# A change to a kernel

A Trainium2 kernel in raw Bass. Each change is traced through the code before it is run; then its result is given, and at the end why.

## The inputs

From the reference program:

~~~python
D_MODEL = 1024
BATCH = 1
SEQ = 1024
DEPTH = 1
DEC_BATCH = 1
DEC_SEQ = 1024
PAST_LEN = 128
N_RET_HEADS = 8
RET_QK_DIM = D_MODEL // 16
RET_V_DIM = D_MODEL // N_RET_HEADS
RET_QK = N_RET_HEADS * RET_QK_DIM
RET_V = N_RET_HEADS * RET_V_DIM
CHUNK = 128
ROPE_BASE = 10000.0
POOL_WINDOWS = (2, 4, 8, 16)
N_POOL_GROUPS = 4
POOL_WIDTH = D_MODEL // 2
POOL_GROUP_IN = POOL_WIDTH // N_POOL_GROUPS
POOL_GROUP_OUT = D_MODEL // N_POOL_GROUPS
D_FF = 128 * ((8 * D_MODEL // 3 + 127) // 128)
CONV_WIDTH = 3
N_MOD = 6
EPS = 1e-6
IN_WIDTH = 2 * RET_QK + 2 * RET_V + POOL_WIDTH + 2 * D_MODEL
IN_SPLITS = (RET_QK, 2 * RET_QK, 2 * RET_QK + RET_V, 2 * RET_QK + 2 * RET_V,
             2 * RET_QK + 2 * RET_V + POOL_WIDTH, 2 * RET_QK + 2 * RET_V + POOL_WIDTH + D_MODEL)
kernel_name = "gated_retention_pool_encoder"
_drawn_inputs = setup_inputs
def setup_inputs(seed: int = 0) -> dict:
    key = jax.random.key(seed)
    ks = jax.random.split(key, 24)
    f32 = jnp.float32
    nrm = lambda k, shape, scale: jax.random.normal(k, shape, f32) * scale
    base_logit = jnp.log(2.0 ** (5.0 + jnp.arange(N_RET_HEADS, dtype=f32)) - 1.0)
    return {
        "x_prompt": nrm(ks[0], (BATCH, SEQ, D_MODEL), 1.0),
        "x_sample": nrm(ks[1], (DEC_BATCH, DEC_SEQ, D_MODEL), 1.0),
        "c_prompt": nrm(ks[2], (BATCH, D_MODEL), 1.0),
        "c_sample": nrm(ks[3], (DEC_BATCH, D_MODEL), 1.0),
        "w_ada": nrm(ks[4], (DEPTH, D_MODEL, N_MOD * D_MODEL), D_MODEL ** -0.5),
        "b_ada": nrm(ks[5], (DEPTH, N_MOD * D_MODEL), 0.02),
        "g_mix": 1.0 + nrm(ks[6], (DEPTH, D_MODEL), 0.05),
        "w_in": nrm(ks[7], (DEPTH, D_MODEL, IN_WIDTH), D_MODEL ** -0.5),
        "ret_decay_f": base_logit[None, :] + nrm(ks[8], (DEPTH, N_RET_HEADS), 0.1),
        "ret_decay_b": base_logit[None, :] + nrm(ks[9], (DEPTH, N_RET_HEADS), 0.1),
        "ret_gn_gain": 1.0 + nrm(ks[10], (DEPTH, RET_V), 0.05),
        "w_pool_grp": nrm(ks[11], (DEPTH, N_POOL_GROUPS, POOL_GROUP_IN, POOL_GROUP_OUT), POOL_GROUP_IN ** -0.5),
        "pool_scale": 1.0 + nrm(ks[12], (DEPTH, D_MODEL), 0.1),
        "w_out": nrm(ks[13], (DEPTH, D_MODEL, D_MODEL), D_MODEL ** -0.5),
        "g_ffn": 1.0 + nrm(ks[14], (DEPTH, D_MODEL), 0.05),
        "w_up": nrm(ks[15], (DEPTH, D_MODEL, 2 * D_FF), D_MODEL ** -0.5),
        "conv_w": nrm(ks[16], (DEPTH, CONV_WIDTH, 2 * D_FF), CONV_WIDTH ** -0.5),
        "conv_b": nrm(ks[17], (DEPTH, 2 * D_FF), 0.02),
        "w_down": nrm(ks[18], (DEPTH, D_FF, D_MODEL), D_FF ** -0.5),
        "g_final": 1.0 + nrm(ks[19], (D_MODEL,), 0.05),
    }
def setup_inputs(seed=0):
    import zlib
    import numpy as np
    out = dict(_drawn_inputs(seed))
    spreads = {}
    factors = {'ret_gn_gain': 4.165, 'conv_b': 4.596}
    for name, (base, spread) in spreads.items():
        noise = np.random.default_rng([zlib.crc32(name.encode()), seed]).standard_normal(out[name].shape)
        drawn = base * np.exp(spread * noise) if base else spread * noise
        out[name] = __import__('jax').numpy.asarray(drawn.astype(out[name].dtype))
    for name, factor in factors.items():
        out[name] = (out[name] * factor).astype(out[name].dtype)
    return out
~~~

## The kernel

This version passes the check below. Parts that the changes do not touch are left out, as marked.

~~~python
import functools
import itertools
from contextlib import ExitStack
import numpy as np
import concourse.bass as bass
import concourse.mybir as mybir
F32 = mybir.dt.float32
F32R = mybir.dt.float32r
ACT = mybir.ActivationFunctionType
ALU = mybir.AluOpType
P = 128
D = 1024
S = 1024
KC = D // P
TT = S // P
HALF = 512
N_SEQ = 2
# ... lines 18 to 21 left out
FC = D_FF // P
CHUNK_PAIRS = FC // 2
POOL_W = 512
EPS = 1e-6
# ... lines 26 to 34 left out
C_ID = C_DIFN + P
# ... lines 36 to 40 left out
T_DK, T_DC, T_GAIN, T_PS, T_LGF, T_LGB, T_LGQ, T_POOL = 0, 4, 6, 8, 10, 12, 14, 16
T_BUILT = 16
T_ALL = T_BUILT + POOL_COLS
R_BADA, R_GMIX, R_GAIN, R_PS, R_GFFN, R_C, R_GFIN, R_ALL = 0, 48, 56, 64, 72, 80, 96, 104
ADA_RING = KC
ADA_COLS = 2 * D
# ... lines 47 to 51 left out
LATE_RING = 2
LATE_AT = ((0, 0, 0, 0, 2, 2), (2, 2, 2, 2, 2, 2), (2, 2, 2, 2, 2, 2), (2, 2, 0, 0, 0, 0))
OUT_UNIT_AT = (2, 4, 5)
KQ = KC // 2
SETS = FC
PRODUCTS = 7
# ... lines 58 to 62 left out
BANK_A, BANK_C = 2, 1
DOWN_BANK = (0, 2, 1, 3)
STEPS_DOWN = PRODUCTS * CHUNK_PAIRS
# ... lines 66 to 72 left out
RING = 8
OPEN_IN = (32, 32, 0, 0, 0, 0, 0, 0)
UP_LOADS = 4 * (SETS - 2)
LOADS = UP_LOADS + 2 * STEPS_DOWN
# ... lines 77 to 83 left out
NORM_AT = [m for m in range(3 * CHUNK_PAIRS + 7, STEPS_DOWN) if m % CHUNK_PAIRS not in (3, 4, 5, 6)][:20]
STAT_BANK, RSTD_BANK = (5, 1), (7, 3)
OUT_BANK = (2, 3, 0, 1)
OUT_STORED = PAIRS - 1
OUT_STEPS = PRODUCTS * PAIRS
OUT_LOADS = OUT_STEPS + PRODUCTS * OUT_STORED
# ... lines 90 to 95 stand in the diff
    TIMES = {"first": 1, "mix": PAIRS, "out": 1, "mid": 1, "ffn": 1, "swap": 1, "last": 1}
    def __init__(self, sem, setup=0, **per):
        self.sem, self.setup, self.per = sem, setup, per
    def at(self, where, n):
        region, seq, it = where
        base = self.setup + n
        for r, _ in self.ORDER[:self.ORDER.index((region, seq))]:
            base += sum(self.counts(r))
        return self.sem, base + sum(self.counts(region)[:it])
# ... lines 105 to 107 left out
STEPS = {
# ... lines 109 to 122 left out
SET_BANK = (0, 3, 0)
# ... lines 124 to 133 left out
def mix_slots():
    slots, before, held = {}, {}, {}
# ... lines 136 to 171 left out
    half = DK // 2
    inv = np.float32(10000.0) ** (-np.arange(half, dtype=np.float32) / np.float32(half))
    ang = np.arange(S, dtype=np.float32)[:, None] * inv[None, :].astype(np.float32)
    for col, f in ((C_COS, np.cos), (C_SIN, np.sin)):
# ... lines 176 to 193 left out
def encoder_program(nc, x, xt, vec, conv, w_ada, w_late, c_row, w_in, decay_f, decay_b, w_pool, w_out, w_up, w_down, consts, y):
    ctx = ExitStack()
    with ctx:
        def sb(name, shape, dt=F32, stack=ctx):
            return stack.enter_context(nc.sbuf_tensor(name, shape, dt))
        def sem(name):
            return ctx.enter_context(nc.semaphore(name))
        ps = ctx.enter_context(nc.psum_tensor("ps", [P, 4, 2 * HALF], F32))
        ps_row = ps[:, :, :].rearrange("p a b -> p (a b)")
        def at(name, kib, shape, dt=F32):
            return nc.alloc_sbuf_tensor_at(name, shape, dt, offset=FIXED + int(kib * 1024))
        cst = sb("cst", [P, C_ALL])
        ones = sb("ones", [P, P])
        vecT = sb("vecT", [P, R_ALL])
        convT = sb("convT", [P, 2 * FC, 4])
        modT = sb("modT", [P, N_SEQ, 48])
# ... lines 210 to 215 left out
        y_ms = sb("y_ms", [P, TT])
        y_rstd = sb("y_rstd", [P, TT])
# ... lines 218 to 223 left out
        ident = cst[:, C_ID:C_ID + P]
        xT = [at(f"xT{s}", (0, 112)[s], [P, KC, S]) for s in range(N_SEQ)]
# ... lines 226 to 281 left out
        y_sq = [[at(f"y_sq{s}_{half}", kib, [P, KC, HALF]) for half, kib in enumerate((180, (96, 0)[s]))]
                for s in range(N_SEQ)]
        y_diag = at("y_diag", 184, [P, S])
        y_row = at("y_row", 180, [P, S])
# ... lines 286 to 289 left out
        def tally(name, setup=0, **per):
            return Tally(sem(name), setup, **per)
# ... lines 292 to 344 left out
        t_hi = tally("t_hi_done", 0, mid=4)
        t_lo = tally("t_lo_done", 0, mid=4)
# ... lines 347 to 365 stand in the diff
        dec_done = tally("dec_done", 0, mix=2)
        wpool_in = tally("wpool_in", 0, mix=16)
# ... lines 368 to 395 left out
        ring_in = [tally(f"ring_in{r}", 0, mix=16 * sum((j + 6) % RING == r for j in range(MIX_LOADS)), out=16 * sum((j + 4) % RING == r for j in range(OUT_LOADS)),
                         ffn=OPEN_IN[r] + 16 * sum((j + 4) % RING == r for j in range(LOADS)))
# ... lines 398 to 416 left out
        a_lo = tally("a_lo_done", 0, out=OUT_STEPS, ffn=STEPS_DOWN)
        down_done = tally("down_done", 0, **{r: PRODUCTS * (n + 3) for r, n in STEPS_OF.items()})
        x_updated = tally("x_updated", 0, out=4 * PRODUCTS, ffn=4 * PRODUCTS)
# ... lines 420 to 524 left out
        def act_of(seq, m):
            return [act_ring[seq][:, m % ACT_RING, n, :] for n in range(2)]
        def bank_of_set(s):
# ... lines 528 to 537 stand in the diff
            return slice(n * HALF, (n + 1) * HALF)
        def slot_of(where, step):
            return place(where[0], step)[0]
        def filled(where, step):
            slot, turn = place(where[0], step)
            return full[slot].at(where, turn)
# ... lines 544 to 548 left out
        def sq_view(ap, n):
            return ap.rearrange("p (a b) -> p a b", a=n)
# ... lines 551 to 558 left out
        def _(sp):
            sp.dma_start(cst[:, C_ID:C_ID + P], consts[:, C_ID:C_ID + P]).then_inc(const_in, 16)
            sp.dma_start(vecT[:, :], vec).then_inc(vec_in, 16)
# ... lines 562 to 564 left out
            def early_tile(half, k):
                if half:
                    sp.wait_ge(ada_used, k + 1)
                cols = w_ada_v[:, k, 0:ADA_COLS].rearrange("p (a b) -> p a b", a=2)[:, :, half * HALF:(half + 1) * HALF]
# ... lines 569 to 716 left out
            def store_y(where, places, ready):
                seq = where[1]
                for half, d in places:
                    sp.wait_ge(*ready(half, d))
                    sp.dma_start(y[seq * D + d * P:seq * D + (d + 1) * P, half_of(half)],
                                 xT[seq][:, d, half_of(half)]).then_inc(y_out.sem, 16)
# ... lines 723 to 725 left out
            for seq in range(N_SEQ):
# ... lines 727 to 831 left out
                for j in range(LOADS):
# ... lines 833 to 836 left out
                    if seq == 0 and j == UP_LOADS + 40:
                        unit_store(CHUNK_PAIRS - 1)
                    if j % 8 == 4 and 12 <= j <= UP_LOADS + 4:
                        store_gated(where, (j - 12) // 8)
                    if j == UP_LOADS + 28:
# ... lines 842 to 853 stand in the diff
                pe.wait_ge(*mix_hi.at(where, q + 1))
                pe.wait_ge(*mix_lo.at(where, q + 1))
                return [mix_out(where[2], q)[:, n, :] for n in range(2)]
            def weight_piece(where, piece):
                q = PIECE_NO[piece]
                pe.wait_ge(*piece_hi.at(where, q + 1))
                pe.wait_ge(*piece_lo.at(where, q + 1))
                return [piece_slot(q)[:, n, :] for n in range(2)]
            def product(where, s, o):
                seq, w, i = where[1], weight_piece(where, ("set", s, o)), ORDER_UP[o]
                piece = PRODUCT_PIECE[i]
                bank = {0: bank_of_set(s), 1: BANK_A, 2: BANK_C, 3: BANK_C}.get(i, bank_of_set(s))
                for k in range(KQ):
                    high, low = hc_hi[seq][:, piece, k, :], hc_lo[seq][:, piece, k, :]
                    cols = slice(k * P, (k + 1) * P)
                    for n, (a, b) in enumerate(((w[0], high), (w[1], high), (w[0], low))):
                        ins = pe.matmul(ps_row[:, half_of(bank)], a[:, cols], b, start=i in (0, 1, 3) and k == 0 and n == 0,
                                        stop=k == KQ - 1 and n == 2, skip_group_check=True)
                ins.then_inc(product_done.sem, 1)
# ... lines 873 to 948 left out
            def opening_sets(where, mid):
                seq = where[1]
                def row(s, l, half, w, piece, piece_lo, k, passes, start, stop):
                    high, low = hc_hi[seq][:, piece, k, :], piece_lo[:, k, :]
                    cols = slice(k * P, (k + 1) * P)
# ... lines 954 to 976 left out
                def second_half(s, l, part, w, k):
                    piece, low = ((6, hc_hi[seq][:, 5, :, :]), (2, hc_lo[seq][:, 2, :, :]))[part]
# ... lines 979 to 992 left out
            def bank_free(where, n, j):
# ... lines 994 to 999 left out
                else:
                    pe.wait_ge(*x_updated.at(where, 4 * (n - 2) + j + 1))
# ... lines 1002 to 1008 stand in the diff
                    high, low = act_of(seq, m)
                    for j in range(4):
# ... lines 1011 to 1014 left out
                        bank = 4 * (n % 2) + DOWN_BANK[j]
                        for p, (a, b) in enumerate(((w[0], high), (w[1], high), (w[0], low))):
                            ins = pe.matmul(ps_row[:, half_of(bank)], a[:, j * P:(j + 1) * P], b,
                                            start=i in (0, 1, 3) and c == 0 and p == 0,
                                            stop=c == CHUNK_PAIRS - 1 and p == 2, skip_group_check=True)
                        if c == CHUNK_PAIRS - 1:
                            ins.then_inc(down_done.sem, 1)
                    if c < CHUNK_PAIRS - 1:
# ... lines 1023 to 1050 stand in the diff
                if half:
                    pe.wait_ge(*y_row_done.at(where, 1))
                pe.matmul(ps_row[:, half_of(Y_RSTD_BANK[where[0]])], ones[:, :], y_diag[:, half_of(half)],
                          start=True, stop=True).then_inc(y_spread.sem, 1)
            def turn(where, step, source):
                slot = slot_of(where, step)
                for t in range(TT):
                    ins = pe.transpose(ps[:, slot, t * P:(t + 1) * P], source(t), ident)
                ins.then_inc(full[slot].sem, 1)
            def spread_rstd(where, halves=(0, 1)):
                slot = slot_of(where, "R0")
                for b in halves:
                    pe.wait_ge(*diag_done.at(where, b + 1))
                    of_half = diag[1 if where[0] == "swap" else 0][:, b * HALF:(b + 1) * HALF]
                    pe.matmul(ps[:, slot, b * HALF:(b + 1) * HALF], ones[:, :], of_half,
                              start=True, stop=True).then_inc(full[slot].sem, 1)
# ... lines 1067 to 1093 left out
            def first_qkv(where, pre):
                count, seq = [0], where[1]
                def qkv_step(w, k, t):
                    slot = (1, 2, 3, 0)[t // 2]
# ... lines 1098 to 1245 left out
            for seq in range(N_SEQ):
                kT, tokb, kdp, merged, qT, qdT = mix_buffers[seq][:6]
                pre = ("swap", 0, 0) if seq else first
                for pr in range(PAIRS):
# ... lines 1250 to 1282 left out
                    def branch_b(h):
                        slot = slot_of(where, f"BB{h}")
# ... lines 1285 to 1324 left out
                for n in range(PRODUCTS):
                    out_product(("out", seq, 0), n)
                mid = ("mid", seq, 0)
                where = ("ffn", seq, 0)
                opening_sets(where, mid)
                for s in range(2, SETS):
                    ordinary_set(where, s)
# ... lines 1332 to 1339 stand in the diff
                _, seq, pr = where
                kind, n, o = mix_kind(pr, q)
# ... lines 1342 to 1347 left out
                act.activation(mix_out(pr, q)[:, 0, :], mix_raw(mix_load(pr, q)), ACT.Copy).then_inc(mix_hi.sem, 1)
# ... lines 1349 to 1352 left out
            def copy_qkv(where, o):
# ... lines 1354 to 1360 left out
                act.activation(dst, sq_view(ps[:, Q_SLOT[ORDER_UP[o]], :], 4), ACT.Copy).then_inc(q_copied.sem, 1)
            def copy_unit(where, s, o):
# ... lines 1363 to 1376 left out
                bank = BANK_C if o == 1 else SET_BANK[s]
# ... lines 1378 to 1452 left out
            def t_piece_high(where, n):
# ... lines 1454 to 1457 left out
                if seq and n == 0:
                    act.wait_ge(*y_stat.at(("swap", 0, 0), 2))
                elif seq and n == 1:
                    act.wait_ge(*y_out.at(("swap", 0, 0), 16 * 2 * KC))
                piece, source = t_source(seq, n)
                act.activation(piece[0], source, ACT.Copy).then_inc(h_hi.sem, 1)
            def square_x(where, t):
# ... lines 1465 to 1468 left out
                act.activation(x_spare[:, t % 2, :] if seq else x_tile(seq, t), x_tile(seq, t), ACT.Square,
                               scale=D ** -0.5, accum_out=x_ms[:, t:t + 1]).then_inc(x_squared.sem, 1)
            def load_x(seq, t):
                act.dma_start(x_tile(seq, t), x[seq * S + t * P:seq * S + (t + 1) * P, :]).then_inc(x_in[t].sem, 16)
            def load_turned(k):
                act.dma_start(xT[1][:, k, :], xt[D + k * P:D + (k + 1) * P, :]).then_inc(xt_in[k].sem, 16)
            def square_y(where, half, d):
                seq = where[1]
                act.wait_ge(*x_updated.at(("ffn", seq, 0), x_final(half, d)))
                n = d if half else (d + 4) % KC
                act.activation(y_sq[seq][half][:, n, :], xT[seq][:, d, half_of(half)], ACT.Square,
                               scale=D ** -0.5).then_inc(y_squared.sem, 1)
            def take_y_row(where, half):
# ... lines 1482 to 1490 stand in the diff
                               ps[:, slot_of(where, "R0"), half_of(half)], ACT.Copy).then_inc(rrow_done.sem, 1)
            def modulate_piece(where, seq, shift, scale, i):
                k, begin, end = pieces[where[0]][i]
                act.wait_ge(*tn_done.at(where, i + 1))
                a, b = modT[:, seq, scale + k:scale + k + 1], modT[:, seq, shift + k:shift + k + 1]
                at_k = xT[seq][:, k, begin:end]
                act.activation(h_plain(0, k, begin, end), wide(at_k, begin, end), ACT.Identity, bias=b, scale=a)
                act.activation(at_k, at_k, ACT.Identity, bias=b, scale=a).then_inc(hf_done.sem, 1)
            def piece_high(where, q):
# ... lines 1500 to 1512 left out
                act.activation(piece_slot(q)[:, 0, :], piece_raw(q), ACT.Copy).then_inc(piece_hi.sem, 1)
            def square_mid(mid, seq, half, d):
                n = d if half else (d + 4) % KC
                act.wait_ge(*x_updated.at(("out", seq, 0), x_final(half, d)))
                act.activation(sq[seq][n][:, half_of(half)], xT[seq][:, d, half_of(half)], ACT.Square,
                               scale=D ** -0.5).then_inc(sq_done.sem, 1)
# ... lines 1519 to 1645 left out
            for seq in range(N_SEQ):
# ... lines 1647 to 1799 left out
                for m in range(4, STEPS_DOWN):
# ... lines 1801 to 1820 left out
                    if n == 5 and 6 < c:
                        square_y(end, 0, c - 3)
                    if n == 6 and 4 <= c < 8:
                        square_y(end, 0, c - 4)
                    if seq == 1 and n == 2 and 4 <= c < 8:
                        square_y(end, 1, c - 4)
                if seq == 0:
# ... lines 1828 to 1838 stand in the diff
                _, seq, pr = where
                kind, n, o = mix_kind(pr, q)
# ... lines 1841 to 1847 left out
                if ORDER_UP[o] == 0:
                    pool.wait_ge(*ring_loaded(where, loads[1]))
                    pool.wait_ge(*ring_loaded(where, loads[2]))
                    pool.tensor_tensor(a21, a21, a22, ALU.add).then_inc(mix_summed.sem, 1)
# ... lines 1852 to 1861 left out
            def inverse_root(dst, src):
                return pool.tensor_tensor(dst, src, mhalf[:, 0:src.shape[1]], ALU.pow)
            def silu_of_rows(seq):
                rows = late_rows[seq][0][:, :]
                pool.wait_ge(sil_tanh, 2 + seq)
                pool.tensor_tensor(rows, rows, silu_row[seq][:, :], ALU.mult).then_inc(sil_rows, 1)
                pool.wait_ge(sil_rows, seq + 1)
                pool.tensor_tensor(silu_row[seq][:, :], silu_row[seq][:, :], rows, ALU.add).then_inc(sil_step, 1)
            def rstd_of_x(where):
                pool.wait_ge(*x_squared.at(where, TT))
                pool.tensor_scalar(x_ms[:, :], x_ms[:, :], EPS, None, ALU.add).then_inc(x_eps.sem, 1)
                pool.wait_ge(*x_eps.at(where, 1))
                inverse_root(rstd[:, :], x_ms[:, :]).then_inc(rstd_done.sem, 1)
            def add_squares(where, half, dst, other, n):
                pool.wait_ge(*squared(where, half, other))
                if n:
                    pool.wait_ge(*low_sums(where, half, n))
                a, b = (y_sq[where[1]][half][:, d, :] for d in (dst, other))
                pool.tensor_tensor(a, a, b, ALU.add).then_inc(y_low.sem, 1)
            def rstd_of_y(where, half):
                pool.wait_ge(*y_msq.at(where, half + 1))
                inverse_root(y_rstd[:, 4 * half:4 * half + 4],
                             y_ms[:, 4 * half:4 * half + 4]).then_inc(y_rstd_done.sem, 1)
            def squares_of_y(where, half, sums):
                for n, dst, other in sums:
# ... lines 1887 to 1895 stand in the diff
                pool.tensor_tensor(piece_slot(q)[:, 1, :], piece_raw(q), piece_slot(q)[:, 0, :].bitcast(F32),
                                   ALU.subtract).then_inc(piece_lo.sem, 1)
# ... lines 1898 to 1902 left out
                if ORDER_UP[o] == 0:
                    pool.wait_ge(*ring_loaded(where, before + 1))
                    pool.wait_ge(*ring_loaded(where, before + 2))
                    pool.tensor_tensor(a21, a21, a22, ALU.add).then_inc(up_sum.sem, 1)
# ... lines 1907 to 1916 left out
            def out_low(where, m):
                high, low = out_piece(m)
                pool.wait_ge(*out_hi.at(where, m + 1))
                pool.tensor_tensor(low, ring_slot(out_load_of(m)), high.bitcast(F32), ALU.subtract).then_inc(out_lo.sem, 1)
            def low_squares(mid, half, which=range(3)):
                before = sq_done.at(mid, 0 if half else 4)
                for n in which:
# ... lines 1924 to 1926 left out
                    dst, other = (sq[mid[1]][i][:, half_of(half)] for i in (0, n + 1))
# ... lines 1928 to 1939 left out
            for seq in range(N_SEQ):
# ... lines 1941 to 1947 left out
                for pr in range(PAIRS):
                    pair = ("mix", seq, pr)
                    for q in range((6 if seq else 4) if pr == 0 else 0, MIX_PIECES[pr]):
                        at_q = mix_kind(pr, q)
                        mix_low(pair, q)
                        if at_q in (("set", 1, 6), ("set", 2, 3)):
# ... lines 1954 to 1957 left out
                            inverse_root(grs[:, :], veps[:, :]).then_inc(grs_done.sem, 1)
# ... lines 1959 to 1968 left out
                for half in range(2):
                    pool.wait_ge(*msq_done.at(mid, half + 1))
                    inverse_root(rstd[:, 4 * half:4 * half + 4], msq[:, 4 * half:4 * half + 4]).then_inc(rstd_done.sem, 1)
# ... lines 1972 to 1979 left out
                for q in range(8, len(PIECES)):
                    piece_low(where, q)
                    m = q - OPEN_PIECES - UP_PIECES
                    if seq == 0 and m == 28:
                        rstd_of_x(end)
# ... lines 1985 to 1999 stand in the diff
            def step(ins):
                ins.then_inc(table_step, 1)
                steps[0] += 1
                dve.wait_ge(table_step, steps[0])
# ... lines 2004 to 2011 stand in the diff
                dve.tensor_tensor(sq_view(y_diag[:, half_of(half)], 4), ident.unsqueeze(1).to_broadcast([P, 4, P]),
                                  y_rstd[:, 4 * half:4 * half + 4].unsqueeze(2).to_broadcast([P, 4, P]),
# ... lines 2014 to 2029 stand in the diff
                    if b == 0 or where[0] != "swap":
                        dve.wait_ge(*rstd_done.at(where, b + 1))
                    dve.tensor_tensor(sq_view(dst[:, b * HALF:(b + 1) * HALF], 4), ident.unsqueeze(1).to_broadcast([P, 4, P]),
                                      rstd[:, 4 * b:4 * b + 4].unsqueeze(2).to_broadcast([P, 4, P]),
                                      ALU.mult).then_inc(diag_done.sem, 1)
            def norm_scale(where, seq, factor, i):
                k, begin, end = pieces[where[0]][i]
                dve.wait_ge(*xt_in[k].at(where, 16))
                at_k = xT[seq][:, k, begin:end]
                dve.tensor_tensor(at_k, at_k, factor[:, begin:end], ALU.mult).then_inc(tn_done.sem, 1)
            def norm_low(where, seq, i):
                k, begin, end = pieces[where[0]][i]
# ... lines 2042 to 2044 left out
                dve.tensor_tensor(h_plain(1, k, begin, end), wide(xT[seq][:, k, begin:end], begin, end),
                                  h_plain(0, k, begin, end).bitcast(F32), ALU.subtract).then_inc(hlo_done.sem, 1)
# ... lines 2047 to 2055 left out
            def square_sum(mid, seq, half, n):
                dst, other = (0, 4 + n) if half else ((4, 5), (4, 6), (4, 7), (0, 4))[n]
# ... lines 2058 to 2069 left out
            def mean_square(mid, half):
                dve.wait_ge(*stat_summed.at(mid, half + 1))
                col = STAT_BANK[half] * HALF
# ... lines 2073 to 2294 left out
            for seq in range(N_SEQ):
# ... lines 2296 to 2731 left out
                side_before(where, SETS - 1, 1)
                side_after(where, SETS - 1, 1)
# ... lines 2734 to 2739 stand in the diff
                    if 5 <= m < 9:
                        gated_sums(where, CHUNK_PAIRS - 1, (m - 5,))
                    if seq == 0 and 10 <= m < 14:
# ... lines 2743 to 2748 stand in the diff
                        i = NORM_AT.index(m)
                        if i == 0:
                            norm_scale(end, 1, rrow[1][:, :], 0)
                        elif i == 19:
                            norm_low(end, 1, 9)
                        elif i % 2:
# ... lines 2755 to 2770 stand in the diff
    from concourse.bass_utils import run_bass_kernel_spmd
    x = np.concatenate([np.asarray(x_prompt), np.asarray(x_sample)], 0).reshape(N_SEQ, S, D)
# ... lines 2773 to 2798 left out
~~~

## The check

Each version is built for the chip and then run in the instruction-level simulator with its race detector on. The run must end, and the outputs must be finite and agree with the reference within bounds. A version can fail by a data race, a semaphore race, a deadlock, NaN or inf, wrong values, a read of memory that it has not written, or a refusal by the build. The simulator fills memory that was never written with NaN and refuses most reads of bytes that still belong to an earlier tile.

## Change 1, to the kernel above

~~~diff
--- before.py
+++ after.py
@@ -90,6 +90,9 @@
 STEPS_OF = {"out": PAIRS, "ffn": CHUNK_PAIRS}
 GATE_OF = {"out": 16, "ffn": 40}
 Y_STAT_BANK, Y_RSTD_BANK = {"swap": 0, "last": 4}, {"swap": 1, "last": 5}
+LAST_STEPS = (CHUNK_PAIRS - 3, CHUNK_PAIRS - 2, CHUNK_PAIRS - 1)
+QUARTER = HALF // 2
+QUARTER_STAT, QUARTER_ROW = (4, 6), (4, 5)
 class Tally:
     ORDER = (("first", 0), ("mix", 0), ("out", 0), ("mid", 0), ("ffn", 0), ("swap", 0), ("mix", 1), ("out", 1),
              ("mid", 1), ("ffn", 1), ("last", 1))
@@ -347,19 +350,20 @@
         tn_done = tally("tn_done", 0, first=KC + 4, swap=KC + 2)
         hf_done = tally("h_full_done", 0, first=KC + 4, swap=KC + 2)
         hlo_done = tally("h_lo_done", 0, first=KC + 4, swap=KC + 2)
-        y_squared = tally("y_squared", 0, swap=2 * KC, last=2 * KC)
-        y_low = tally("y_sum_low", 0, swap=11, last=10)
-        y_gained = tally("y_times_gain", 0, last=4)
-        y_low_scaled = tally("y_scaled_by_pool", 0, last=4)
-        y_stat = tally("y_stat_summed", 0, swap=2, last=2)
-        y_msq = tally("y_msq_done", 0, swap=2, last=2)
-        y_rstd_done = tally("y_rstd_done", 0, swap=2, last=2)
-        y_diag_done = tally("y_diag_done", 0, swap=2, last=2)
-        y_spread = tally("y_rstd_spread", 0, swap=2, last=2)
-        y_row_done = tally("y_row_done", 0, swap=2, last=1)
+        y_squared = tally("y_squared", 0, swap=2 * KC, last=KC + 4 + 8)
+        y_low = tally("y_sum_low", 0, swap=11, last=6 + 5)
+        y_paired = sem("y_squares_paired")
+        y_gained = tally("y_times_gain", 0, last=6)
+        y_low_scaled = tally("y_scaled_by_pool", 0, last=3 + 6)
+        y_stat = tally("y_stat_summed", 0, swap=2, last=3)
+        y_msq = tally("y_msq_done", 0, swap=2, last=3)
+        y_rstd_done = tally("y_rstd_done", 0, swap=2, last=3)
+        y_diag_done = tally("y_diag_done", 0, swap=2, last=3)
+        y_spread = tally("y_rstd_spread", 0, swap=2, last=3)
+        y_row_done = tally("y_row_done", 0, swap=2, last=3)
         x_eps = tally("x_plus_eps", 0, first=2, swap=1)
-        y_scaled = tally("y_scaled", 0, swap=2 * KC, last=4 + KC)
-        y_out = tally("y_out", 0, swap=16 * 2 * KC, last=16 * 2 * KC)
+        y_scaled = tally("y_scaled", 0, swap=2 * KC, last=5 + 10)
+        y_out = tally("y_out", 0, swap=16 * 2 * KC, last=16 * (KC + 7))
         pair_set = tally("pair_set", 0, mix=1)
         dec_based = tally("dec_based", 0, mix=1)
         dec_arg = tally("dec_arg", 0, mix=2)
@@ -528,10 +532,28 @@
             return 3 if s % 2 else 0
         def squared(where, half, n):
             if where[0] == "last":
-                return y_squared.at(where, {(1, 0): 0, (0, 0): 4, (0, 1): 4, (1, 1): 8}[half, n // 4] + n + 1)
+                return y_squared.at(where, {(1, 0): 0, (0, 0): 4, (0, 1): 4}[half, n // 4] + n + 1)
             return y_squared.at(where, KC * half + n + 1)
         def low_sums(where, half, n):
             return y_low.at(where, n + ((3, 0) if where[0] == "last" else (0, 7))[half])
+        def quarter_done(q, j):
+            return down_done.at(("ffn", 1, 0), (PRODUCTS - 1) * (CHUNK_PAIRS + 3) + LAST_STEPS[0] + 4 * q + j + 1)
+        def quarter_x(q, j):
+            return x_updated.at(("ffn", 1, 0), 4 * (PRODUCTS - 1) + 4 * q + j + 1)
+        def quarter_squared(q, d):
+            return y_squared.at(("last", 1, 0), KC + 4 + 4 * q + d - 4 + 1)
+        def quarter_low(n):
+            return y_low.at(("last", 1, 0), 6 + n)
+        def of_last(sums, q):
+            return sums.at(("last", 1, 0), 1 + q + 1)
+        def quarter_scaled(n):
+            return y_scaled.at(("last", 1, 0), 5 + n)
+        def quarter_low_scaled(n):
+            return y_low_scaled.at(("last", 1, 0), 3 + n)
+        def quarter_of(q):
+            return slice(HALF + q * QUARTER, HALF + (q + 1) * QUARTER)
+        def of_quarter(q):
+            return slice(q * QUARTER, (q + 1) * QUARTER)
         def x_final(half, d):
             return {(1, 0): 4, (0, 0): 20, (0, 1): 16, (1, 1): 24}[half, d // 4] + d % 4 + 1
         def half_of(n):
@@ -842,12 +864,27 @@
                         store_gated(where, CHUNK_PAIRS - 1)
                     ring_load(where, j)
             def ready_at_end(half, d):
-                if half:
-                    return y_scaled.at(last, 4 + d + 1)
-                return y_scaled.at(last, d + 1) if d < 4 else y_low_scaled.at(last, d - 3)
+                return y_scaled.at(last, d + 1) if d < 5 else y_low_scaled.at(last, d - 4)
+            def store_quarter(q, begin, end):
+                rows = y[D + begin * P:D + end * P, quarter_of(q)].rearrange("(d p) n -> p d n", p=P)
+                sp.dma_start(rows, xT[1][:, begin:end, quarter_of(q)]).then_inc(y_out.sem, 16)
             last = ("last", 1, 0)
-            store_y(last, [(0, d) for d in (4, 5, 0, 1, 6, 2, 3, 7)] + [(1, d) for d in range(KC)], ready_at_end)
-            sp.wait_ge(*y_out.at(("last", 1, 0), 16 * 2 * KC))
+            store_y(last, [(0, d) for d in (0, 5, 1, 2, 6, 3, 4, 7)], ready_at_end)
+            sp.wait_ge(*quarter_scaled(5))
+            store_quarter(0, 3, KC)
+            sp.wait_ge(*quarter_low_scaled(3))
+            store_quarter(0, 0, 3)
+            sp.wait_ge(*quarter_scaled(7))
+            store_quarter(1, 3, 5)
+            sp.wait_ge(*quarter_low_scaled(5))
+            store_quarter(1, 0, 2)
+            sp.wait_ge(*quarter_scaled(9))
+            store_quarter(1, 5, 7)
+            sp.wait_ge(*quarter_scaled(10))
+            store_quarter(1, 7, KC)
+            sp.wait_ge(*quarter_low_scaled(6))
+            store_quarter(1, 2, 3)
+            sp.wait_ge(*y_out.at(("last", 1, 0), 16 * (KC + 7)))
         @block.tensor
         def _(pe):
             def mix_weights(where, q):
@@ -1002,7 +1039,8 @@
             def down_product(where, n):
                 seq, i = where[1], ORDER_DOWN[n]
                 end = ("last", 1, 0) if seq else ("swap", 0, 0)
-                for c in range(CHUNK_PAIRS):
+                ends = n == PRODUCTS - 1 and seq == 1
+                for c in range(LAST_STEPS[0] if ends else CHUNK_PAIRS):
                     m = n * CHUNK_PAIRS + c
                     w = weight_piece(where, ("down", n, c))
                     pe.wait_ge(*a_lo.at(where, m + 1))
@@ -1023,28 +1061,54 @@
                         ins.then_inc(down_done.sem, 1)
                     if n == 2 and c == 8 and seq == 0:
                         spread_rstd(end)
+                    if n == 6 and seq == 1 and c == 5:
+                        statistics_of_y(end, 0)
                     if n == 6 and seq == 1 and c == 7:
-                        statistics_of_y(end, 0)
-                    if n == 6 and seq == 1 and c == 9:
                         spread_y(end, 0)
+                if ends:
+                    last_steps(where, n)
+            def last_steps(where, n):
+                seq = where[1]
+                steps = []
+                for c in LAST_STEPS:
+                    m = n * CHUNK_PAIRS + c
+                    w = weight_piece(where, ("down", n, c))
+                    pe.wait_ge(*a_lo.at(where, m + 1))
+                    high, low = act_of(seq, m)
+                    steps += [(w[0], high), (w[1], high), (w[0], low)]
+                for q, j in itertools.product(range(2), range(4)):
+                    begin = (4 * (n % 2) + DOWN_BANK[j]) * HALF + q * QUARTER
+                    if q:
+                        pe.wait_ge(*quarter_x(0, j))
+                    for p, (a, b) in enumerate(steps):
+                        ins = pe.matmul(ps_row[:, begin:begin + QUARTER], a[:, j * P:(j + 1) * P], b[:, of_quarter(q)],
+                                        start=False, stop=p == len(steps) - 1, skip_group_check=True)
+                    ins.then_inc(down_done.sem, 1)
+                    if (q, j) == (1, 2):
+                        pe.wait_ge(*quarter_low(4))
+                        statistics_of_quarter(0, 0).then_inc(y_stat.sem, 1)
+            def statistics_of_quarter(q, slot):
+                for t in range(2):
+                    col = (QUARTER_STAT[q] + (t if q else 0)) * HALF + (8 if q else t)
+                    at_t = slice(q * QUARTER + t * P, q * QUARTER + (t + 1) * P)
+                    ins = pe.matmul(ps_row[:, col:col + 1], y_sq[1][1][:, slot, at_t], ones[:, 0:1],
+                                    start=slot == 0, stop=q == 0 or slot == KC - 1)
+                return ins
+            def spread_quarter(q):
+                pe.wait_ge(*of_last(y_diag_done, q))
+                begin = QUARTER_ROW[q] * HALF
+                pe.matmul(ps_row[:, begin:begin + QUARTER], ones[:, :], y_diag[:, quarter_of(q)],
+                          start=True, stop=True).then_inc(y_spread.sem, 1)
             def statistics_of_y(where, half):
-                at_end = half == 1 and where[0] == "last"
-                slots = (0, 4, 5, 6, 7) if at_end else (0, 2, 4, 6) if half else (0,)
-                if at_end:
-                    pe.wait_ge(*y_row_done.at(where, 1))
-                def column(n, t):
-                    col = (4 + t) * HALF + 4 if at_end else Y_STAT_BANK[where[0]] * HALF + 4 * half + t
-                    return pe.matmul(ps_row[:, col:col + 1], y_sq[where[1]][half][:, n, t * P:(t + 1) * P], ones[:, 0:1],
-                                     start=n == 0, stop=n == slots[-1])
-                if at_end:
-                    for n in slots:
-                        pe.wait_ge(*(squared(where, half, n) if n else low_sums(where, half, 3)))
-                        for t in range(4):
-                            ins = column(n, t)
+                slots = (0, 2, 4, 6) if half else (0,)
+                if where[0] == "last":
+                    pe.wait_ge(y_paired, 4)
                 else:
                     pe.wait_ge(*low_sums(where, half, 4 if half else 7))
-                    for t, n in itertools.product(range(4), slots):
-                        ins = column(n, t)
+                for t, n in itertools.product(range(4), slots):
+                    col = Y_STAT_BANK[where[0]] * HALF + 4 * half + t
+                    ins = pe.matmul(ps_row[:, col:col + 1], y_sq[where[1]][half][:, n, t * P:(t + 1) * P], ones[:, 0:1],
+                                    start=n == 0, stop=n == slots[-1])
                 ins.then_inc(y_stat.sem, 1)
             def spread_y(where, half):
                 pe.wait_ge(*y_diag_done.at(where, half + 1))
@@ -1332,8 +1396,15 @@
                 for n in range(PRODUCTS):
                     down_product(where, n)
             last = ("last", 1, 0)
-            statistics_of_y(last, 1)
-            spread_y(last, 1)
+            pe.wait_ge(*quarter_low(5))
+            statistics_of_quarter(1, 0)
+            for slot in (5, 6, 7):
+                pe.wait_ge(*quarter_squared(1, slot))
+                ins = statistics_of_quarter(1, slot)
+            ins.then_inc(y_stat.sem, 1)
+            spread_quarter(0)
+            pe.wait_ge(*y_row_done.at(last, 1))
+            spread_quarter(1)
         @block.scalar
         def _(act):
             def mix_high(where, q):
@@ -1482,9 +1553,19 @@
                 act.wait_ge(*y_spread.at(where, half + 1))
                 act.activation(y_row[:, half_of(half)], ps_row[:, half_of(Y_RSTD_BANK[where[0]])],
                                ACT.Copy).then_inc(y_row_done.sem, 1)
-            def gain_y(where, d):
-                at_d = xT[where[1]][:, d, half_of(0)]
+            def gain_y(where, half, d):
+                at_d = xT[where[1]][:, d, half_of(half)]
+                act.wait_ge(*squared(where, half, d if half else (d + 4) % KC))
                 act.activation(at_d, at_d, ACT.Copy, scale=vecT[:, R_GFIN + d:R_GFIN + d + 1]).then_inc(y_gained.sem, 1)
+            def square_quarter(q, j):
+                act.wait_ge(*quarter_x(q, j))
+                act.activation(y_sq[1][1][:, 4 + j, of_quarter(q)], xT[1][:, 4 + j, quarter_of(q)], ACT.Square,
+                               scale=D ** -0.5).then_inc(y_squared.sem, 1)
+            def take_quarter_row(q):
+                begin = QUARTER_ROW[q] * HALF
+                act.wait_ge(*of_last(y_spread, q))
+                act.activation(y_row[:, quarter_of(q)], ps_row[:, begin:begin + QUARTER],
+                               ACT.Copy).then_inc(y_row_done.sem, 1)
             def row_factors(where, half):
                 act.wait_ge(*filled(where, f"R{half}"))
                 act.activation(rrow[1 if where[0] == "swap" else 0][:, half_of(half)],
@@ -1828,11 +1909,15 @@
                     for q in range(3):
                         mix_high(("mix", 1, 0), q)
                 else:
-                    for d in range(4, KC):
-                        gain_y(end, d)
+                    for d in range(5, KC):
+                        gain_y(end, 0, d)
                     take_y_row(end, 0)
-                    for d in range(4, KC):
-                        square_y(end, 1, d)
+                    for d in range(3):
+                        gain_y(end, 1, d)
+                    for q, j in itertools.product(range(2), range(4)):
+                        square_quarter(q, j)
+                    take_quarter_row(0)
+                    take_quarter_row(1)
         @block.gpsimd
         def _(pool):
             def mix_low(where, q):
@@ -1887,9 +1972,24 @@
                     add_squares(where, half, dst, other, n)
             def scale_low(where, d):
                 pool.wait_ge(*y_row_done.at(where, 1))
-                pool.wait_ge(*y_gained.at(where, d - 3))
+                pool.wait_ge(*y_gained.at(where, d - 4))
                 at_d = xT[where[1]][:, d, half_of(0)]
                 pool.tensor_tensor(at_d, at_d, y_row[:, half_of(0)], ALU.mult).then_inc(y_low_scaled.sem, 1)
+            def add_quarter(q, slot):
+                pool.wait_ge(*quarter_squared(q, slot))
+                if q == 0 and slot > 4:
+                    pool.wait_ge(*quarter_low(slot - 4))
+                a, b = (y_sq[1][1][:, n, of_quarter(q)] for n in (0, slot))
+                pool.tensor_tensor(a, a, b, ALU.add).then_inc(y_low.sem, 1)
+            def rstd_of_quarter(q):
+                pool.wait_ge(*of_last(y_msq, q))
+                cols = slice(4 + 2 * q, 6 + 2 * q)
+                inverse_root(y_rstd[:, cols], y_ms[:, cols]).then_inc(y_rstd_done.sem, 1)
+            def scale_low_quarter(q, d):
+                pool.wait_ge(*of_last(y_row_done, q))
+                pool.wait_ge(*y_gained.at(("last", 1, 0), 3 + d + 1))
+                at_d = xT[1][:, d, quarter_of(q)]
+                pool.tensor_tensor(at_d, at_d, y_row[:, quarter_of(q)], ALU.mult).then_inc(y_low_scaled.sem, 1)
             Y_SUMS = ((0, 0, 1), (1, 2, 3), (2, 0, 2), (3, 4, 5), (4, 0, 4), (5, 6, 7), (6, 0, 6))
             def piece_low(where, q):
                 pool.wait_ge(*piece_hi.at(where, q + 1))
@@ -1985,15 +2085,25 @@
                     if m in (64, 66, 71):
                         at_m = (64, 66, 71).index(m)
                         squares_of_y(end, 0, ((0, 0, 1), (1, 2, 3), (2, 0, 2))[at_m:at_m + 1])
-                    if m >= 73:
+                    if seq == 0 and m >= 73:
                         squares_of_y(end, 0, ((3, 4, 5), (4, 6, 7), (5, 4, 6), (6, 0, 4))[m - 73:m - 72])
+                    if seq == 1 and m == STEPS_DOWN - 2:
+                        rstd_of_y(end, 0)
                     if seq == 1 and m in (28, 31, 34):
                         squares_of_y(end, 1, Y_SUMS[(m - 28) // 3:(m - 28) // 3 + 1])
             last = ("last", 1, 0)
-            rstd_of_y(last, 0)
-            for d in range(4, KC):
-                scale_low(last, d)
-            rstd_of_y(last, 1)
+            scale_low(last, 5)
+            add_quarter(0, 4)
+            scale_low(last, 6)
+            for slot in range(5, KC):
+                add_quarter(0, slot)
+            add_quarter(1, 4)
+            rstd_of_quarter(0)
+            scale_low(last, 7)
+            scale_low_quarter(0, 0)
+            rstd_of_quarter(1)
+            for q, d in ((0, 1), (0, 2), (1, 0), (1, 1), (1, 2)):
+                scale_low_quarter(q, d)
         @block.vector
         def _(dve):
             steps = [0]
@@ -2004,8 +2114,7 @@
             def mean_of_y(where, half):
                 dve.wait_ge(*y_stat.at(where, half + 1))
                 col = Y_STAT_BANK[where[0]] * HALF + 4 * half
-                sums = ps_row[:, 4 * HALF + 4::HALF] if half and where[0] == "last" else ps_row[:, col:col + 4]
-                dve.tensor_scalar(y_ms[:, 4 * half:4 * half + 4], sums, EPS,
+                dve.tensor_scalar(y_ms[:, 4 * half:4 * half + 4], ps_row[:, col:col + 4], EPS,
                                   None, ALU.add).then_inc(y_msq.sem, 1)
             def diagonal_of_y(where, half):
                 dve.wait_ge(*y_rstd_done.at(where, half + 1))
@@ -2014,16 +2123,44 @@
                                   ALU.mult).then_inc(y_diag_done.sem, 1)
             def scale_y(where, half, ds):
                 seq = where[1]
-                from_bank = half == 1 and where[0] == "last"
-                if from_bank:
-                    dve.wait_ge(*y_spread.at(where, 2))
-                else:
-                    dve.wait_ge(*y_row_done.at(where, half + 1))
-                factor = ps_row[:, half_of(Y_RSTD_BANK[where[0]])] if from_bank else y_row[:, half_of(half)]
+                dve.wait_ge(*y_row_done.at(where, half + 1))
                 for d in ds:
                     at_d = xT[seq][:, d, half_of(half)]
-                    dve.scalar_tensor_tensor(at_d, at_d, vecT[:, R_GFIN + d:R_GFIN + d + 1], factor,
+                    dve.scalar_tensor_tensor(at_d, at_d, vecT[:, R_GFIN + d:R_GFIN + d + 1], y_row[:, half_of(half)],
                                              ALU.mult, ALU.mult).then_inc(y_scaled.sem, 1)
+            def pair_squares(n):
+                dst, other = ((4, 5), (6, 7), (4, 6), (0, 4))[n]
+                if n < 2:
+                    dve.wait_ge(*squared(("last", 1, 0), 0, other))
+                else:
+                    dve.wait_ge(y_paired, n)
+                if n == 3:
+                    dve.wait_ge(*low_sums(("last", 1, 0), 0, 3))
+                a, b = (y_sq[1][0][:, i, :] for i in (dst, other))
+                dve.tensor_tensor(a, a, b, ALU.add).then_inc(y_paired, 1)
+            def update_quarter(q, j):
+                dve.wait_ge(*quarter_done(q, j))
+                begin = DOWN_BANK[j] * HALF + q * QUARTER
+                at_x, gate = xT[1][:, 4 + j, quarter_of(q)], GATE_OF["ffn"] + 4 + j
+                dve.scalar_tensor_tensor(at_x, ps_row[:, begin:begin + QUARTER], modT[:, 1, gate:gate + 1], at_x,
+                                         ALU.mult, ALU.add).then_inc(x_updated.sem, 1)
+            def mean_of_quarter(q):
+                dve.wait_ge(*of_last(y_stat, q))
+                col = QUARTER_STAT[q] * HALF
+                sums = ps_row[:, col + 8::HALF] if q else ps_row[:, col:col + 2]
+                dve.tensor_scalar(y_ms[:, 4 + 2 * q:6 + 2 * q], sums, EPS, None, ALU.add).then_inc(y_msq.sem, 1)
+            def diagonal_of_quarter(q):
+                dve.wait_ge(*of_last(y_rstd_done, q))
+                dve.tensor_tensor(sq_view(y_diag[:, quarter_of(q)], 2), ident.unsqueeze(1).to_broadcast([P, 2, P]),
+                                  y_rstd[:, 4 + 2 * q:6 + 2 * q].unsqueeze(2).to_broadcast([P, 2, P]),
+                                  ALU.mult).then_inc(y_diag_done.sem, 1)
+            def scale_quarter(q, ds):
+                dve.wait_ge(*of_last(y_spread, q))
+                begin = QUARTER_ROW[q] * HALF
+                for d in ds:
+                    at_d = xT[1][:, d, quarter_of(q)]
+                    dve.scalar_tensor_tensor(at_d, at_d, vecT[:, R_GFIN + d:R_GFIN + d + 1],
+                                             ps_row[:, begin:begin + QUARTER], ALU.mult, ALU.mult).then_inc(y_scaled.sem, 1)
             def diagonal(where, halves=(0, 1)):
                 dst = diag_mid if where[0] == "mid" else diag[1 if where[0] == "swap" else 0]
                 for b in halves:
@@ -2734,6 +2871,9 @@
                 end = ("last", 1, 0) if seq else ("swap", 0, 0)
                 for m in range(4, STEPS_DOWN):
                     n, c = m // CHUNK_PAIRS, m % CHUNK_PAIRS
+                    if seq and m == STEPS_DOWN - 1:
+                        mean_of_y(end, 0)
+                        diagonal_of_y(end, 0)
                     act_low(where, m)
                     if m == 4:
                         gated(where, SETS - 1)
@@ -2743,6 +2883,11 @@
                         unit_sum(CHUNK_PAIRS - 1, m - 10)
                     if n and 3 <= c < 7:
                         update_x(where, n - 1, c - 3)
+                    if seq and n == PRODUCTS - 1 and c == 6:
+                        pair_squares(0)
+                    if seq and n == PRODUCTS - 1 and c == 7:
+                        for i in range(1, 4):
+                            pair_squares(i)
                     if seq == 0 and m == 31:
                         diagonal(end)
                     if seq == 0 and m in NORM_AT:
@@ -2755,16 +2900,29 @@
                             norm_scale(end, 1, rrow[1][:, :], (i + 1) // 2)
                         else:
                             norm_low(end, 1, i // 2 - 1)
-                if seq:
-                    mean_of_y(end, 0)
-                    diagonal_of_y(end, 0)
-                for j in range(4):
+                for j in range(4) if seq == 0 else ():
                     update_x(where, PRODUCTS - 1, j)
             last = ("last", 1, 0)
-            scale_y(last, 0, range(4))
-            mean_of_y(last, 1)
-            diagonal_of_y(last, 1)
-            scale_y(last, 1, range(KC))
+            scale_y(last, 0, (0,))
+            update_quarter(0, 0)
+            scale_y(last, 0, (1,))
+            update_quarter(0, 1)
+            scale_y(last, 0, (2,))
+            update_quarter(0, 2)
+            update_quarter(0, 3)
+            scale_y(last, 0, (3,))
+            update_quarter(1, 0)
+            scale_y(last, 0, (4,))
+            update_quarter(1, 1)
+            update_quarter(1, 2)
+            mean_of_quarter(0)
+            update_quarter(1, 3)
+            diagonal_of_quarter(0)
+            mean_of_quarter(1)
+            scale_quarter(0, (3, 4))
+            diagonal_of_quarter(1)
+            scale_quarter(0, (5, 6, 7))
+            scale_quarter(1, range(3, KC))
 def kernel(x_prompt, x_sample, c_prompt, c_sample, w_ada, b_ada, g_mix, w_in, ret_decay_f, ret_decay_b,
            ret_gn_gain, w_pool_grp, pool_scale, w_out, g_ffn, w_up, conv_w, conv_b, w_down, g_final):
     import concourse.bacc as bacc
~~~

### Trace

1. Hunks in order.
   - Constants: LAST_STEPS, QUARTER=256, QUARTER_STAT=(4,6), QUARTER_ROW=(4,5).
   - Tallies: "last" counts are resized and semaphore y_paired is new.
   - Helpers: quarter indices into down_done, x_updated, y_squared, y_low, y_scaled and y_low_scaled.
   - SP: the final stores become 8 half stores and 7 quarter stores.
   - PE: product 6 of sequence 1 stops after c=7, then `last_steps` finishes it by column quarters in banks 0, 2, 1, 3. Statistics move to c==5 and the spread to c==7. Quarter statistics use banks 4, 6, 7 and quarter spreads banks 4, 5.
   - ACT: `gain_y` takes a half; `square_quarter` and `take_quarter_row` are new.
   - Pool: quarter sums, roots and low scales; `rstd_of_y` moves to m=75.
   - DVE: `pair_squares` and the quarter update, mean, diagonal and scale; the tail is reordered.

2. Numbers: D_FF = 128*22, so FC=22, CHUNK_PAIRS=11, STEPS_DOWN=77, LAST_STEPS=(8,9,10). down_done gives 14 per product. Product 6 gives 8 increments for c=0..7, assuming the `if c < CHUNK_PAIRS - 1` branch increments once. `quarter_done(0,0)` is 6*14+8+1 = 93, the first increment of `last_steps`, and (1,3) is 100. The tally total for ffn is 98, yet no region after ("ffn",1) counts down_done, so the excess shifts no wait. x_updated runs to 32 against 28 in the same harmless way.

3. Do the squares agree? Sequence 1 squares half 1 d=0..3 at n=2 (counts 1-4). Half 0 slots 0..3 come at n=5, c=7..10 (5-8), and slots 4..7 at n=6, c=4..7 (9-12). `quarter_squared(0,4)` is 12+1, the first `square_quarter`; (1,7) is 20, equal to KC+4+8. y_low gets three at m=28,31,34, three at 64,66,71, then four q0 adds and one q1 add, for 11. `quarter_low(4)`=10 and `quarter_low(5)`=11 match that order.

4. Is `pair_squares` ordered? n=0 waits slot 5 and n=1 waits slot 7, which cover the lower slots on ACT's in-order queue. n=2 waits y_paired 2; n=3 waits y_paired 3 and y_low 6, so slot 0 already holds slots 0..3. The total in slot 0 is complete before `pe.wait_ge(y_paired, 4)` passes.

5. Can the earlier statistics deadlock? PE stalls after m=71 until DVE reaches m=73, and after m=73 until the diagonal, placed before DVE's `act_low(76)`. Pool blocks at m=75 on y_msq, which DVE posts at m=76. This needs activations 74 and 75 and piece 75 to be made while PE has finished only m=73, and `last_steps` then holds three pieces and three activations at once. ACT_RING and the piece ring size are left out. The four steps before `range(4, STEPS_DOWN)` suggest a lead of four, but nothing printed settles it.

6. Tail order for deadlock. DVE scales d=0 after `y_row_done` 1, which needs only PE's c==7 spread and ACT's queue. PE (1,0) waits quarter_x(0,0), DVE's second tail item. PE after (1,2) waits y_low 10; Pool's adds wait on ACT squares, and those wait on x updates 25..28, all already issued by DVE. `mean_of_quarter(0)` follows update (1,2), and PE's statistic precedes (1,3), so `update_quarter(1,3)` is reached. Pool's root for q=1 stands behind `scale_low_quarter(0,0)`, which needs ACT's row copy and hence y_spread 2, which PE posts after the q1 statistics. No cycle appears in the printed lines.

7. SBUF aliasing: y_row at 180 KiB covers slots 0 and 1 of y_sq[1][0], and y_diag at 184 covers slots 2 and 3. The diagonal writes slot 2 after mean, statistics, y_paired 4 and y_low 6, so Pool's reads of slots 2 and 3 are finished. y_row quarters overwrite slot 1, consumed by Pool's first add. Both close by that chain.

8. Stores: y_scaled values 1-5 are half 0 d=0..4; 6-10 are q0 d=3..7; 11-15 are q1 d=3..7. SP waits 10, 12, 14 and 15 for the ranges 3:8, 3:5, 5:7 and 7:8. y_low_scaled values 1-3 are d=5,6,7; 4-6 are q0 d=0..2; 7-9 are q1. SP waits 6, 8 and 9. Fifteen stores give 16*(KC+7). y_gained goes 3 then 3, matching d-4 and 3+d+1. All agree.

9. PSUM accumulation: the `last_steps` matmuls use start=False on columns that c=0..7 already wrote, so they add. `quarter_x(0,j)` keeps PE's quarter 1 writes out of the bank DVE is reading. Quarter statistics of q=1 use banks 6 and 7 separately, so neither start clears the other. `ps_row[:, 3080::512]` yields columns 3080 and 3592, two as y_ms needs. Bank 4 is rewritten by the spread only after `y_diag_done` 2, behind the mean.

10. Who reads bank 4 after `spread_quarter(0)`? ACT runs `act.wait_ge(*of_last(y_spread, q))`, then copies `ps_row[:, begin:begin + QUARTER]` with begin 4*512. DVE's `scale_quarter` waits on the same `of_last(y_spread, q)` and takes the same `ps_row[:, begin:begin + QUARTER]` as an operand, for d=3,4 and later 5,6,7. Does anything order the two? DVE waits on no y_row_done for the quarter, and ACT waits on no y_scaled. Both are released by one increment. ACT's queue is by then past its eight squares, since the q1 squares had to finish before PE reached this spread.

11. The removed code let only DVE read the last half's row from its bank, and ACT's earlier read of bank 5 was fenced by y_row_done. The Trainium skill's PSUM page says two different engines touching one bank and quadrant at once raise PSUM_COLLISION, ScalarE read against VectorE read included, with wrong data for the readers. Step 10 is that pairing on all four quadrants. Bank 5 repeats it: `take_quarter_row(1)` against `scale_quarter(1, ...)`, where DVE may arrive later because of `scale_quarter(0, (5, 6, 7))`, still unordered.

12. Remaining legality: the store views step partitions only in dim 0 on the SBUF side, and Pool touches SBUF only. `update_quarter` and `scale_quarter` have one PSUM tensor input each, which the skill's limit of one allows.

13. Weighing: counts, aliasing and tail order close. The hidden ring depths in step 5 are a lesser risk. The fault with printed lines behind it is the unordered ACT and DVE read of banks 4 and 5, released by the same semaphore value. Both are reads of the same bytes, so a detector that ignores read pairs would let the version through; under the bank rule it is a conflict. The forecast is a PSUM bank conflict, with real uncertainty.

Verdict before the run: it fails with a data race (chance of passing: 46 in 100).

### Result

The version failed with a data race.

~~~text
PsumBankConflict: PSUM bank conflict (core 0): Activation READ(ps) and the earlier DVE READ(ps) both use PSUM bank 4, partitions 0-31, and nothing orders them: the earlier instruction is DVE instruction #2120 and engine Activation is only synchronized with DVE instructions through #2117.
Prior Instruction I-29152 : DVE TensorScalarPtr out=[dt.float32@xT1_50_set+4608:[[8192, 128], [1, 256]]] in=[dt.float32@xT1_50_set+4608:[[8192, 128], [1, 256]], dt.float32@vecT_set+100:[[104, 128], [1, 1]], dt.float32@ps_set+2048:[[4096, 128], [1, 256]]] op0=AluOpType.mult reverse0=False op1=AluOpType.mult reverse1=False apply_transpose=False is_tensor_scalar_addr=False is_scalar_tensor_tensor=True is_tensor_tensor_scan=False negate_second_output=False  update:S[y_scaled]++1
Current Instruction I-22159 : ACT Activation wait:S[y_rstd_spread]>=4 out=[dt.float32@y_row_147_set+512:[[1024, 128], [1, 256]]] in=[dt.float32@ps_set+2048:[[4096, 128], [1, 256]], 0, 1, 0] func=ActivationFunctionType.Copy  update:S[y_row_done]++1
~~~

## Trying a fix

Steps 10 and 11 found it: DVE #2120 is `scale_quarter`'s bank 4 read, and ACT's copy, waiting `S[y_rstd_spread]>=4`, is ordered only through #2117. A repair can order each quarter's readers; waiting on the copy's `y_row_done` in `scale_quarter` covers banks 4 and 5 and delays no copy.

~~~diff
--- before.py
+++ after.py
@@ -2156,5 +2156,5 @@
                                   ALU.mult).then_inc(y_diag_done.sem, 1)
             def scale_quarter(q, ds):
-                dve.wait_ge(*of_last(y_spread, q))
+                dve.wait_ge(*of_last(y_row_done, q))
                 begin = QUARTER_ROW[q] * HALF
                 for d in ds:
~~~

`take_y_row` posts the first `y_row_done` of `last` and the two quarter copies post the second and third, so `of_last(y_row_done, q)` names the right copy, itself behind `y_spread`. ACT needs nothing from the held DVE scales: the first diagonal is already issued, and the second precedes `scale_quarter(1, ...)`. No count or space changes. A second fault in lines not printed, such as ring depths, is the remaining risk. Chance of passing: 88 in 100.

The patched version passed the check.

The passing run confirms that waiting for ACT's copy orders the bank 4 readers; the bank 5 order was not tested alone, and the version was not run on a chip. The patch cures the fault and gives up the overlap of copy and scaling. "ACT needs nothing from the held DVE scales" is false, and "delays no copy" is unsupported: `diagonal_of_quarter(1)`, which the quarter 1 copy needs, follows the held `scale_quarter(0, (3, 4))` in DVE's queue. Reading `y_row` behind the same wait would also do.

## Why change 1 failed

The deciding rule is on the Trainium skill's PSUM page: ScalarE and VectorE may not use one bank and quadrant at once, and two reads count. In the passing kernel only DVE read the last half's row from PSUM, and `pe.wait_ge(*y_row_done.at(where, 1))` fenced ACT's earlier copy. By that page a chip would be harmed if the reads overlapped in time: `PSUM_COLLISION`, status 1004, wrong data for the readers.

The trace in hindsight. Step 10 decided it by setting ACT's copy and DVE's operand beside the one wait both use; step 11 supplied the bank rule. Step 10 is too wide in one point: DVE's reads for d=5,6,7 follow `diagonal_of_quarter(1)`, which waits for Pool's `rstd_of_quarter(1)`, and Pool issues that behind `scale_low_quarter(0, 0)`, which waits for ACT's quarter 0 copy (step 6 has part of this chain); only d=3 and 4 are unordered with that copy.

Recounted and agreeing: 14 `down_done` per product (16 for product 6 of sequence 1), 93 and 100, `y_low` total 11, store waits 10, 12, 14, 15 and 6, 8, 9, statistic columns 3080 and 3592.

Step 5 rested on left-out ring depths, and step 2 on an assumed increment of a branch. The patched version keeps the same early statistics and the same counts and passes, so neither stops the simulator. Step 13's doubt whether read pairs count is settled: they do.

To carry over. When a change adds a second engine reading a PSUM result that one increment announces, check that the two readers are ordered or use different banks or quadrants, because the PSUM page counts ScalarE and VectorE reads of one bank and quadrant as a collision.
